# A change to a kernel

A Trainium2 kernel in Tile. Each change is traced through the code before it is run; then its result is given, and at the end why.

## The inputs

From the reference program:

~~~python
D_MODEL = 1024
BATCH = 1
SEQ = 512
DEPTH = 2
GRID_W = 64
CTX_LEN = 256
ROPE_THETA = 10000.0
NORM_EPS = 1e-6
NEG_INF = -1e30
BLOCK = 128
WINDOW = 128
A_HEADS = 8
A_KV_HEADS = 2
A_HEAD_DIM = 64
B_HEADS = 4
B_QK_DIM = 64
B_V_DIM = 2 * B_QK_DIM
A_Q_W = A_HEADS * A_HEAD_DIM
A_KV_W = A_KV_HEADS * A_HEAD_DIM
B_QK_W = B_HEADS * 2 * B_QK_DIM
B_V_W = B_HEADS * B_V_DIM
AB_Q_W = A_Q_W + B_QK_W
AB_IN_W = AB_Q_W + 2 * A_KV_W + B_QK_W + B_V_W
AB_OUT_W = A_Q_W + B_V_W
C_HEADS = 16
C_Q_LORA = 384
C_KV_LORA = 256
C_NOPE = 64
C_ROPE = 32
C_V = 64
C_IN_W = C_Q_LORA + C_KV_LORA + C_ROPE
C_OUT_W = C_HEADS * C_V
FFN_HIDDEN = ((8 * D_MODEL + 3 * 256 - 1) // (3 * 256)) * 256
N_EVEN = (DEPTH + 1) // 2
N_ODD = DEPTH // 2
F32 = jnp.float32
kernel_name = 'hybrid_dit_swa_diff_mla_prefix'
_drawn_inputs = setup_inputs
def setup_inputs(seed: int = 0) -> dict:
    key = jax.random.key(seed)
    ks = jax.random.split(key, 20)
    def nrm(k, shape, scale):
        return jax.random.normal(k, shape, F32) * scale
    d = D_MODEL
    return {
        'x': nrm(ks[0], (BATCH, SEQ, d), 1.0),
        'c': nrm(ks[1], (BATCH, d), 1.0),
        'ctx': nrm(ks[2], (BATCH, CTX_LEN, d), 1.0),
        'c_ctx': nrm(ks[3], (d,), 1.0),
        'ada_w': nrm(ks[4], (DEPTH, d, 6 * d), 0.5 * d ** -0.5),
        'ada_b': nrm(ks[5], (DEPTH, 6 * d), 0.01),
        'norm_g': 1.0 + nrm(ks[6], (DEPTH, 4, d), 0.05),
        'ffn_w13': nrm(ks[7], (DEPTH, d, 2 * FFN_HIDDEN), d ** -0.5),
        'ffn_w2': nrm(ks[8], (DEPTH, FFN_HIDDEN, d), FFN_HIDDEN ** -0.5),
        'ab_w_in': nrm(ks[9], (N_EVEN, d, AB_IN_W), d ** -0.5),
        'ab_w_out': nrm(ks[10], (N_EVEN, AB_OUT_W, d), AB_OUT_W ** -0.5),
        'ab_sink': nrm(ks[11], (N_EVEN, A_HEADS), 0.5),
        'diff_lambda': nrm(ks[12], (N_EVEN, 4, B_QK_DIM), 0.1),
        'diff_subln_g': 1.0 + nrm(ks[13], (N_EVEN, B_V_DIM), 0.05),
        'mla_w_in': nrm(ks[14], (N_ODD, d, C_IN_W), d ** -0.5),
        'mla_q_norm_g': 1.0 + nrm(ks[15], (N_ODD, C_Q_LORA), 0.05),
        'mla_kv_norm_g': 1.0 + nrm(ks[16], (N_ODD, C_KV_LORA), 0.05),
        'mla_wq_b': nrm(ks[17], (N_ODD, C_Q_LORA, C_HEADS * (C_NOPE + C_ROPE)), C_Q_LORA ** -0.5),
        'mla_wkv_b': nrm(ks[18], (N_ODD, C_KV_LORA, C_HEADS * (C_NOPE + C_V)), C_KV_LORA ** -0.5),
        'mla_w_out': nrm(ks[19], (N_ODD, C_OUT_W, d), C_OUT_W ** -0.5),
    }
def setup_inputs(seed=0):
    import zlib
    import numpy as np
    out = dict(_drawn_inputs(seed))
    spreads = {}
    factors = {'ab_sink': 55.296,
     'diff_lambda': 3.827,
     'diff_subln_g': 3.257,
     'mla_q_norm_g': 8.0,
     'mla_kv_norm_g': 3.924}
    for name, (base, spread) in spreads.items():
        noise = np.random.default_rng([zlib.crc32(name.encode()), seed]).standard_normal(out[name].shape)
        drawn = base * np.exp(spread * noise) if base else spread * noise
        out[name] = jnp.asarray(drawn.astype(out[name].dtype))
    for name, factor in factors.items():
        out[name] = (out[name] * factor).astype(out[name].dtype)
    return out
~~~

## The kernel

This version passes the check below. Parts that the changes do not touch are left out, as marked.

~~~python
from contextlib import ExitStack
import numpy as np
import concourse.bass as bass
import concourse.tile as tile
from concourse import mybir
F32 = mybir.dt.float32
F32R = mybir.dt.float32r
BF16 = mybir.dt.bfloat16
AF = mybir.ActivationFunctionType
ALU = mybir.AluOpType
AX = mybir.AxisListType
PSUM = bass.MemoryType.PSUM
DRAM = bass.MemoryType.DRAM
P = 128
D = 1024
NK = D // P
NX = 512
NC = 256
NT = NX + NC
HID = 2816
NF = HID // P
EPS = 1e-6
# ... lines 23 to 25 left out
    parts, at, off = [], {}, 0
# ... lines 27 to 29 left out
        at[name] = (off, a.shape[1])
# ... lines 31 to 41 left out
    return np.concatenate(parts, axis=1), at
def pack_weights(inp):
    parts, at, off = [], {}, 0
# ... lines 45 to 48 left out
        at[name] = (off, a.shape[1])
# ... lines 50 to 93 left out
    return np.stack(out, axis=1).astype(np.float32)
def build(tc, d, cat, wat):
    nc = tc.nc
    top = ExitStack()
    def pool(stack, name, bufs=1, side="left", **kw):
        return stack.enter_context(tc.tile_pool(name=name, bufs=bufs, side=side, reuse_waits="tile", **kw))
    def psum(stack, name, side="left"):
        return stack.enter_context(tc.tile_pool(name=name, bufs=1, side=side, space=PSUM, reuse_waits="tile"))
    def sub(out, a, hi):
        nc.vector.tensor_sub(out, a, hi.bitcast(F32))
    def scale_by(out, a, s):
        nc.gpsimd.tensor_scalar(out, a, s, 1.0, op0=ALU.mult, op1=ALU.mult)
# ... lines 106 to 108 left out
    tiny = pool(top, "tiny", bufs=3)
    wst = pool(top, "wst")
    dram = top.enter_context(tc.tile_pool(name="dram", bufs=1, space=DRAM))
    def ctile(shape, name, dt=F32):
        return cst.tile(shape, dt, tag=name, name=name)
    def small(tag, n=1):
        return tiny.tile([P, 2], F32, tag=tag, name=tag)[:, 0:n]
# ... lines 116 to 121 left out
    ident = ctile([P, P], "ident")
# ... lines 123 to 136 left out
    nhalf = ctile([P, 1], "nhalf")
    nc.gpsimd.memset(nhalf, -0.5)
    ones = ctile([P, 1], "ones")
    nc.gpsimd.memset(ones, 1.0)
    sink = ctile([P, 8], "sink")
# ... lines 142 to 152 left out
    class Ring:
        def __init__(self, *parts):
            self.slots = [(pl, n) for pl, n in parts for _ in range(n)]
            self.at = {}
        def tile(self, shape, dt, tag, name):
            i = self.at[tag] = self.at.get(tag, -1) + 1
            pl, n = self.slots[i % len(self.slots)]
            return pl.tile(shape, dt, tag=tag, name=name, bufs=n)
    def load(src, width, ring=None):
        st = (ring or stage).tile([P, 1024], F32, tag="wst", name="wst")
        nc.sync.dma_start(st[:, 0:width], src)
        return st[:, 0:width]
    def split(wp, st):
        width = st.shape[1]
        h = wp.tile([P, width], F32R, tag="wh", name="wh")
        l = wp.tile([P, width], F32R, tag="wl", name="wl")
        nc.scalar.copy(h, st)
        sub(l, st, h)
        return h, l
    stage = Ring((wst, 3))
    def packed(name, ring=None):
        off, width = wat[name]
        return load(d["wpk"][off:off + P * width].rearrange("(p w) -> p w", p=P), width, ring)
    def unit(wp, name):
        return split(wp, packed(name))
    def mm3_steps(terms, outs, n):
        for k in range(n):
            sh, sl = terms(k)
            for i, (s, m) in enumerate(((sh, 0), (sh, 1), (sl, 0))):
# ... lines 182 to 187 stand in the diff
    def ada_round(l, r, bank, sbt, ring=None):
        acc = bank()
        for k in range(NK):
            st = [load(d["ada_w"][l, k * P:(k + 1) * P, 2048 * r + 1024 * h:2048 * r + 1024 * h + 1024], 1024, ring)
                  for h in range(2)]
            for q in range(4):
                nc.tensor.matmul(acc[32 * q:32 * q + 32, :], scst[:, k, :], st[q // 2][:, 512 * (q % 2):512 * (q % 2) + 512],
                                 start=(k == 0), stop=(k == NK - 1), tile_position=(0, 32 * q))
            yield
        sb = sbt()
        nc.vector.tensor_copy(sb, acc)
        tp = bank()
        for b in range(4):
            nc.tensor.transpose(tp[:, P * b:P * b + P], sb[:, P * b:P * b + P], ident)
        src = tp.rearrange("p (b q r) -> p q b r", b=4, q=4)[:, :, :, 0:2]
        dst = mods[l][:, 16 * r:16 * r + 16, :].rearrange("p (q b) s -> p q b s", q=4)
        bias = adab[:, l, 16 * r:16 * r + 16].rearrange("p (q b) -> p q b", q=4)
        nc.vector.tensor_add(dst, src, bias.unsqueeze(3).to_broadcast([P, 4, 4, 2]))
        def mk(out, chunk, gi, one):
            g = ng[:, l, gi, :].unsqueeze(2).to_broadcast([P, NK, 2])
            nc.vector.scalar_tensor_tensor(out, mods[l][:, 8 * chunk:8 * chunk + 8, :], one, g,
                                           op0=ALU.add, op1=ALU.mult)
        if r == 0:
            mk(amod[l][0], 1, 0, 1.0)
        elif r == 1:
# ... lines 213 to 217 left out
    def steps(gen, n):
        for _ in range(n):
            if next(gen, gen) is gen:
                break
    def gate_rows(l, i, s, ps, dst, tag="nt"):
# ... lines 223 to 229 left out
        nc.scalar.activation(junk, src, AF.Square, scale=float(width) ** -0.5, accum_out=ss)
        nc.gpsimd.tensor_scalar(r, ss, EPS, None, op0=ALU.add)
        nc.gpsimd.tensor_tensor(r, r, nhalf, op=ALU.pow)
# ... lines 233 to 239 left out
        nc.gpsimd.tensor_tensor(r, r, nhalf, op=ALU.pow)
        return r
    def norm_mod(xt, xn, l, i, s, ps, tag, dst, done=None):
# ... lines 243 to 262 left out
    def residual(y, xt, gg, t):
        r = rstd2(y, "re")
        for j, eng in enumerate((nc.gpsimd, nc.vector)):
            c = slice(512 * j, 512 * j + 512)
            nc.vector.scalar_tensor_tensor(t[:, c], y[:, c], r, gg(j), op0=ALU.mult, op1=ALU.mult)
            eng.tensor_add(xt[:, c], xt[:, c], t[:, c])
    xd = [[dram.tile([P, D], F32, tag=f"xd{i}_{t}", name=f"xd{i}_{t}") for t in range(6)] for i in range(3)]
# ... lines 270 to 278 left out
    def halves(hT):
        def x(k):
            return hT[0][:, k, 0:NX], hT[1][:, k, 0:NX]
        def c(k):
            return hT[0][:, k, NX:NT], hT[1][:, k, NX:NT]
        return x, c
    def ktiles(hl, w=P):
        return lambda k: (hl[0][:, w * k:w * k + w], hl[1][:, w * k:w * k + w])
    def make_hT(pl, n=NT):
        return [pl.tile([P, NK, n], F32R, tag=f"hT{i}", name=f"hT{i}") for i in range(2)]
    class PS:
        def __init__(self, pl, bufs):
# ... lines 291 to 296 stand in the diff
    s_kv = ExitStack()
    s_pb = ExitStack()
    s_pa = ExitStack()
    hp = pool(s_pb, "hT_a", side="right")
    hT = make_hT(hp)
    tb = pool(s_pb, "t_b", side="right")
    w_b = pool(s_pb, "w_b", side="right")
    ps_b = psum(s_pb, "ps_big", side="right")
    w_x = pool(s_pa, "w_x", side="right")
    ps_x = psum(s_pa, "ps_x")
    wst_x = pool(s_pa, "wst_x", side="right")
    wring = Ring((w_b, 2), (w_x, 2))
    ring_x = Ring((wst_x, 4))
    bigs = Ring((ps_b, 1), (ps_x, 1))
    s_n = ExitStack()
    tn = pool(s_n, "tn", side="right")
    ring_n = Ring((tn, 7), (wst_x, 4))
    psn = PS(psum(s_n, "psn"), {"nt": 2, "ada": 2})
    def shift_tile():
        return tb.tile([P, NX], F32, tag="ropesh", name="ropesh", bufs=1)
    def blocks(name, scale=None):
        st = packed(name)
        w = st.shape[1] // 2
        res = []
        for j in range(2):
            h, l = (wring.tile([P, 512], F32R, tag=x, name=x)[:, 0:w] for x in ("wh", "wl"))
# ... lines 323 to 334 left out
    with s_n:
# ... lines 336 to 341 left out
        def ada_first(half):
            acc = psn.tile([P, 512], F32, tag="ada", name="ada")
            for k in range(NK):
                st = ring_n.tile([P, 1024], F32, tag="wst", name="wst")
                for q in range(2):
                    c = slice(512 * q, 512 * q + 512)
                    c0 = 1024 * q + 512 * half
# ... lines 349 to 353 left out
            tp = psn.tile([P, 512], F32, tag="ada", name="adat")
            for b in range(4):
                nc.tensor.transpose(tp[:, 64 * b:64 * b + 64], sb[:, P * b:P * b + P], ident[0:64, 0:64])
            src = tp[:, 0:256].rearrange("p (b q r) -> p q b r", b=4, q=2)[:, :, :, 0:2]
# ... lines 358 to 386 left out
    KS, VB = [None] * 5, [None] * 2
    for nm, i in (("KS", 0), ("VA", 0), ("VB", 0), ("VB", 1), ("KS", 1), ("KS", 2), ("KS", 3), ("KS", 4)):
        if nm == "KS":
            KS[i] = kvp.tile([P, 2, NT], F32R, tag=f"KS{i}", name=f"KS{i}")
        elif nm == "VB":
            VB[i] = kvp.tile([P, 2, 6, 256], F32R, tag=f"VB{i}", name=f"VB{i}")
        else:
            VA = kvp.tile([P, 6, 2, 2, 64], F32R, tag="VA", name="VA")
    s_p2 = ExitStack()
    qsp = pool(s_p2, "qs")
    tabs = tb.tile([P, 2, NX], F32, tag="tabs", name="tabs")
    nc.sync.dma_start(tabs, d["tabs"][:, 0:2, :])
    def feat(w):
        big = bigs.tile([P, 1024], F32, tag="big", name="fps")
# ... lines 401 to 403 left out
    def keys(i, w=None):
        big = yield from feat(w or blocks(f"k{i}"))
# ... lines 406 to 408 left out
        for src, c in ((big[:, NX:NT], slice(NX, NT)), (r, slice(0, NX))):
# ... lines 410 to 413 left out
    def queries(i, w=None):
        big = yield from feat(w or blocks(f"q{i}", 0.125))
        rope(big[:, 0:NX], QO[:, i, 0:NX], tabs, 16, shift_tile())
        nc.scalar.copy(QO[:, i, NX:NT], big[:, NX:NT])
    def tok(t, src, slabs, width, n=NK):
# ... lines 419 to 424 left out
    ada = ada_round(0, 1, lambda: ps1.tile([P, 512], F32, tag="nt", name="ada"), shift_tile, ring_x)
# ... lines 426 to 430 left out
    acc = [b[:, c:c + 384] for b in (bigs.tile([P, 1024], F32, tag="big", name="vps") for _ in range(2)) for c in (0, 512)]
    acc += [ps1.tile([P, 512], F32, tag="sm", name="vps")[:, 0:384] for _ in range(2)]
    for k in range(NK):
        steps(ada, 1)
        if k % 2 == 0:
            va = blocks(f"va{k // 2}")
        for t in range(6):
            for i, (a, b) in enumerate(((0, 0), (0, 1), (1, 0))):
                nc.tensor.matmul(acc[t], hT[a][:, k, P * t:P * t + P], va[k % 2][b],
                                 start=(k == 0 and i == 0), stop=(k == NK - 1 and i == 2))
    steps(ada, 99)
    vb = sum((blocks(f"vb{i}") for i in range(2)), [])
    for t in range(6):
        pa = acc[t][:, 0:128].rearrange("p (g d) -> p g d", g=2)
        nc.scalar.copy(VA[:, t, :, 0, :], pa)
        sub(VA[:, t, :, 1, :], pa, VA[:, t, :, 0, :])
        nc.scalar.copy(VB[0][:, 0, t, :], acc[t][:, 128:384])
        sub(VB[0][:, 1, t, :], acc[t][:, 128:384], VB[0][:, 0, t, :])
    for t in range(6):
        ps = ps1.tile([P, 512], F32, tag="sm", name="vps")
        tok(t, hT, vb, 256)(ps[:, 0:256])
        nc.scalar.copy(VB[1][:, 0, t, :], ps[:, 0:256])
        sub(VB[1][:, 1, t, :], ps[:, 0:256], VB[1][:, 0, t, :])
    s_pa.close()
    wring = Ring((w_b, 2))
    bigs = Ring((ps_b, 1))
# ... lines 457 to 463 stand in the diff
    lp = pa.tile([P, 2, 64], F32, tag="p", name="lp", bufs=3)
    nc.vector.tensor_mul(lp, lamv[:, 0:4:2, :], lamv[:, 1:4:2, :])
    le = small("le", 2)
    nc.vector.reduce_sum(le, lp, axis=AX.X)
    nc.scalar.activation(le, le, AF.Exp)
    nc.vector.tensor_sub(nlam, le[:, 1:2], le[:, 0:1])
    nc.vector.tensor_scalar(nlam, nlam, -LAM0, None, op0=ALU.add)
    def stack(f, e, ring):
        q = ring.tile([P, 2, NT], F32R, tag="q" + "ab"[e], name="q" + "ab"[e])
        a, b = slice(64 * e, 64 * e + 64), slice(64 - 64 * e, 128 - 64 * e)
        nc.scalar.copy(q[a, 0, :], QO[a, f, :])
        nc.gpsimd.tensor_sub(q[a, 1, :], QO[a, f, :], q[a, 0, :].bitcast(F32))
        move(q[b], q[a])
        return q[:, 0, :], q[:, 1, :]
    def qk(out, q, ks, t, k0, k1, extra=()):
        nc.tensor.matmul(out, q[0][:, P * t:P * t + P], ks[:, k0:k1], start=True, stop=False)
        nc.tensor.matmul(out, q[1][:, P * t:P * t + P], ks[:, k0:k1], start=False, stop=not extra)
        for n, (o, m) in enumerate(extra):
            nc.tensor.matmul(o, identb, m, start=False, stop=(n == len(extra) - 1))
    def exp_max(ps, p, total, tag="mx"):
        mx = small(tag)
        nc.vector.reduce_max(mx, ps, axis=AX.X, negate=True)
        nc.scalar.activation(p, ps, AF.Exp, bias=mx, accum_out=total)
    def softmax(ps, p):
        sm = small("sum")
        exp_max(ps, p, sm)
        nc.vector.reciprocal(sm, sm)
        return sm
    def transposed(blocks, ps, ptp):
        n = len(blocks)
        tp = ps.tile([P, 512], F32, tag="tp", name="tp")
        for b, a in enumerate(blocks):
            nc.tensor.transpose(tp[:, P * b:P * b + P], a, ident)
        h = ptp.tile([P, 512], F32R, tag="pth", name="pth")[:, 0:P * n]
        l = ptp.tile([P, 512], F32R, tag="ptl", name="ptl")[:, 0:P * n]
        nc.scalar.copy(h, tp[:, 0:P * n])
        sub(l, tp[:, 0:P * n], h)
        return h, l
    def fold(pv, n, dst, r0):
        o = 64 - r0
        nc.scalar.copy(dst, pv[o:o + 64, 0:n])
        nc.vector.tensor_add(dst, pv[r0:r0 + 64, 0:n], dst)
# ... lines 506 to 654 stand in the diff
    qring = Ring((qsp, 1))
    def rest():
# ... lines 657 to 704 stand in the diff
        nc.scalar.copy(T[0][:, i:i + n, :, c], src)
        sub(T[1][:, i:i + n, :, c], src, T[0][:, i:i + n, :, c])
    def wino_first(H, T, t):
        c = slice(P * t, P * t + P)
        wino_put(T, 0, 2, c, H[:, 0:8, c].rearrange("p (a k) t -> p a k t", a=2))
    def wino_rest(H, T, t, tmp):
        b11, b21 = H[:, 0:4, P * t:P * t + P], H[:, 4:8, P * t:P * t + P]
        b12, b22 = H[:, 0:4, P * t + 256:P * t + 384], H[:, 4:8, P * t + 256:P * t + 384]
        c = slice(P * t, P * t + P)
        def one(i, a, b, eng):
            x = tmp.tile([P, 4, P], F32, tag="hf", name="hf", bufs=2)
# ... lines 716 to 718 left out
        if T[0].shape[1] == 8:
            wino_put(T, 7, 1, c, b12.unsqueeze(1))
        wino_put(T, 2, 1, c, b22.unsqueeze(1))
        t1 = one(3, b12, b11, nc.gpsimd)
        one(5, b22, b12, nc.gpsimd)
        t2 = one(4, b22, t1, nc.vector)
        one(6, b21, t2, nc.vector)
    def out_proj(l, src, names, xsrc, xdst, T, order, stack, g0=None):
        wo = pool(stack, f"w_o{l}", bufs=8)
        to = pool(stack, f"t_o{l}", bufs=2)
# ... lines 729 to 763 left out
            y = pso.tile([P, 1024], F32, tag="big", name="y")
# ... lines 765 to 783 left out
    class Ffn:
        def __init__(self, l, stack, name, ps, nw=8, tail_pool=None):
            self.l, self.ps, self.nw = l, ps, nw
            self.tp = tail_pool or pool(stack, name + "t")
            self.wp = pool(stack, name + "w")
            self.fp = pool(stack, name)
        def t(self, shape, tag, bufs, dt=F32):
            pl = self.tp if tag in ("yc", "S", "nh", "yx") else self.wp if tag in ("wh", "wl") else self.fp
            return pl.tile(shape, dt, tag=tag, name=tag, bufs=bufs)
# ... lines 793 to 919 left out
            def copy(ps):
                e = self.t([P, 256], "E", 6)
                nc.scalar.copy(e, ps)
                return e
# ... lines 924 to 1014 left out
    def make_T(pl, n):
        return [pl.tile([P, n, 4, 256], F32R, tag=f"T{m}", name=f"T{m}") for m in range(2)]
    def make_h(pl, tag, n):
        return [pl.tile([P, NK, n], F32R, tag=f"{tag}{m}", name=f"h{m}") for m in range(2)]
    s_t = ExitStack()
    tpool = pool(s_t, "T", side="right")
    T = make_T(tpool, 7)
# ... lines 1022 to 1080 left out
        tp = psf.tile([P, 512], F32, tag=tag, name="ltp")
# ... lines 1082 to 1093 left out
        ps = psf.tile([P, 512], F32, tag=tags[0], name="kvps")
# ... lines 1095 to 1099 left out
    def scratch():
        return lat.tile([P, 512], F32, tag="ln", name="ln", bufs=2)
    def kv_lat_x(p):
# ... lines 1103 to 1108 left out
        if 6 <= p < 10:
            kv_lat(p - 6, scratch, "yy")
        if p == 10:
            k = krT[:, 0:NX]
            rope(k, k, tabm[0:32], 8, scratch()[0:32])
            key_rope(slice(0, NX))
            pss = [psf.tile([P, 512], F32, tag="y", name="qps") for _ in range(4)]
            for k in range(NK):
# ... lines 1117 to 1119 left out
                for t in range(4):
                    for n, (a, b) in enumerate(((0, 0), (0, 1), (1, 0))):
                        nc.tensor.matmul(pss[t][:, 0:384], hx3[a][:, k, P * t:P * t + P], w[b],
                                         start=(k == 0 and n == 0), stop=(k == NK - 1 and n == 2))
            for t in range(4):
                lat_T(t, pss[t], col("qg"), qT, 3, 0, scratch, "y")
    yc = fc.c_pass(hc, kv_lat_x)
    s_fc.close()
    s_l1 = ExitStack()
    s_ma = ExitStack()
    kqp = pool(s_ma, "kq", bufs=2)
    w1p = pool(s_ma, "w_n1", bufs=1)
    kv_x = lambda k: tuple(kvT[m][:, k, 0:NX] for m in range(2))
# ... lines 1133 to 1139 stand in the diff
        scaled(RQ[:, 0, :], RQ[:, 1, :], rq)
        return RQ
    def scaled(hi, lo, a):
# ... lines 1143 to 1149 stand in the diff
        for e in range(2):
            r = 64 * (p % 2) + 32 * e
# ... lines 1152 to 1158 stand in the diff
        nc.scalar.copy(K[:, 0, 0, c], ps)
        sub(K[:, 1, 0, c], ps, K[:, 0, 0, c])
        move(K[0:64, :, 1, c], K[64:128, :, 0, c])
        for e in range(2):
            move(K[64:96, :, e, c], KR[:, :, c])
        return K
    def early(tag):
        return psf.tile([P, 512], F32, tag=tag, name="early")
# ... lines 1167 to 1176 stand in the diff
    for t in (4, 5):
        kv_lat(t, lambda: fc.t([P, 512], "nh", 2), "Ay")
# ... lines 1179 to 1185 stand in the diff
    OT = o1.tile([P, 8, NX], F32, tag="OT", name="OT")
    wp = pool(s_ma, "w_n", bufs=3, side="right")
    vp = pool(s_ma, "v1", bufs=2, side="right")
    pp1 = pool(s_ma, "pp1", bufs=6, side="right")
    pt1 = pool(s_ma, "pt1", bufs=3, side="right")
# ... lines 1191 to 1253 stand in the diff
    tpool = pool(s_t, "T1")
    T = make_T(tpool, 8)
    g0 = tpool.tile([P, 2, NX], F32, tag="g0", name="g0")
    s_o = ExitStack()
    out_proj(1, OT, d["mla_w_out"], lambda t: xd[1][t], lambda t: xd[2][t], T, (0, 1, 2, 3), s_o, g0)
    s_o.close()
    s_l1.close()
    s_f = ExitStack()
    ff = Ffn(1, s_f, "fx1", ffn_psum(s_f, 1), nw=6)
    def finish_x1(t, xt, xn):
        for j in range(2):
            c = slice(512 * j, 512 * j + 512)
            nc.sync.dma_start(d["out"][P * t:P * t + P, c], xt[:, c])
    ff.x_pass(T, lambda t: xd[2][t], finish_x1, pool(s_f, "w2_1"), g0=g0)
    s_f.close()
    s_t.close()
    top.close()
def kernel(**inputs):
    import concourse.bacc as bacc
    from concourse.bass_utils import run_bass_kernel_spmd
# ... lines 1274 to 1289 left out
~~~

## The check

Each version is built for the chip and then run in the instruction-level simulator with its race detector on. The run must end, and the outputs must be finite and agree with the reference within bounds. A version can fail by a data race, a semaphore race, a deadlock, NaN or inf, wrong values, a read of memory that it has not written, or a refusal by the build. The simulator fills memory that was never written with NaN and refuses most reads of bytes that still belong to an earlier tile. Tile gives a tile its slot at its first write; tiles of one tag take their slots in the order in which the code first writes them, while other ready work may be reordered; a deadlock over slots is found when the kernel is built.

## Change 1, to the kernel above

~~~diff
--- before.py
+++ after.py
@@ -182,6 +182,16 @@
                 for ps, mov in outs:
                     nc.tensor.matmul(ps, s, mov(k)[m], start=(k == 0 and i == 0), stop=(k == n - 1 and i == 2))
             yield
+    def mm3_hold(terms, outs, n):
+        for k, _ in enumerate(mm3_steps(terms, outs, n)):
+            if k < n - 1:
+                yield
+    def whole(gen):
+        while True:
+            try:
+                next(gen)
+            except StopIteration as e:
+                return e.value
     def mm3(terms, outs, n):
         for _ in mm3_steps(terms, outs, n):
             pass
@@ -291,6 +301,12 @@
             self.pl, self.bufs = pl, bufs
         def tile(self, shape, dt, tag, name):
             return self.pl.tile(shape, dt, tag=tag, name=name, bufs=self.bufs[tag])
+    class PS2:
+        def __init__(self, tags):
+            self.tags = tags
+        def tile(self, shape, dt, tag, name):
+            pl, n = self.tags[tag]
+            return pl.tile(shape, dt, tag=tag, name=name, bufs=n)
     s_l0 = ExitStack()
     qo = pool(s_l0, "qo")
     QO = qo.tile([P, 8, NT], F32, tag="QO", name="QO")
@@ -457,7 +473,8 @@
     ps_sc = psum(s_p2, "ps_sc")
     s_a = ExitStack()
     pa = pool(s_a, "p_a")
-    ps2 = PS(psum(s_a, "ps_tp"), {"tp": 2})
+    pstp = psum(s_p2, "ps_tp")
+    ps2 = PS2({"tp": (pstp, 2)})
     nlam = ctile([P, 1], "nlam")
     lamv = pa.tile([P, 4, 64], F32, tag="p", name="lamv", bufs=3)
     nc.sync.dma_start(lamv.rearrange("p a b -> p (a b)"), d["diff_lambda"].to_broadcast([P, 256]))
@@ -506,149 +523,146 @@
     def evacuate(tp, hi, lo):
         nc.scalar.copy(hi, tp)
         sub(lo, tp, hi)
-    def head_a(h, q):
-        g = h // 4
-        ks = KS[0][:, g, :]
-        va = [VA[:, t, g].rearrange("p a b -> p (a b)") for t in range(6)]
-        for sc in sct:
-            nc.tensor.matmul(sc[:, 768:769], ident, sink[:, h:h + 1], start=True, stop=True)
-        ptc = None
-        def soft(i):
+    class HeadA:
+        def __init__(self, h, q):
+            self.h, self.q, self.r0 = h, q, 64 * (h % 2)
+            self.ks = KS[0][:, h // 4, :]
+            self.va = [VA[:, t, h // 4].rearrange("p a b -> p (a b)") for t in range(6)]
+            self.p = {}
+        def sinks(self, sc):
+            nc.tensor.matmul(sc[:, 768:769], ident, sink[:, self.h:self.h + 1], start=True, stop=True)
+        def scores(self, i):
             j0, j1 = max(0, i - 1), min(3, i + 1)
             L = P * (j1 - j0 + 1)
             a0 = 512 - L
             ps = sct[i % 2]
+            if i < 2:
+                self.sinks(ps)
             extra = []
             if i > 0:
                 extra.append((ps[:, a0:a0 + P], mleft))
             if i < 3:
                 extra.append((ps[:, 512 - P:512], mright))
-            qk(ps[:, a0:512], q, ks, i, P * j0, P * j1 + P, extra)
-            qk(ps[:, 512:768], q, ks, i, NX, NT)
+            qk(ps[:, a0:512], self.q, self.ks, i, P * j0, P * j1 + P, extra)
+            qk(ps[:, 512:768], self.q, self.ks, i, NX, NT)
             p = pa.tile([P, 644], F32, tag="p", name="p", bufs=3)
             r = softmax(ps[:, a0:769], p[:, 0:L + 257])
             scale_by(p[:, 0:L + 256], p[:, 0:L + 256], r)
-            return p, j0, L
-        def flip(i, p, j0, L):
+            self.p[i] = p, j0, L
+        def context(self, c):
+            if c == 0:
+                self.pc = pa.tile([P, 644], F32, tag="p", name="pc", bufs=3)
+            ps = sct[c]
+            qk(ps[:, 512:768], self.q, self.ks, 4 + c, NX, NT)
+            o = self.pc[:, 257 * c:257 * c + 257]
+            r = softmax(ps[:, 512:769], o)
+            scale_by(o[:, 0:256], o[:, 0:256], r)
+        def flip(self, i):
+            if i == 0:
+                self.ptc = [pa.tile([P, 2, NX], F32R, tag=f"ptc{m}", name=f"ptc{m}") for m in range(2)]
+            p, j0, L = self.p.pop(i)
             n = L // P
             b0 = 2 * j0 + i + 1
-            to = [w[:, b0:b0 + 2 * n - 1:2, :] for w in ptw], [w[:, :, P * i:P * i + P] for w in ptc]
+            to = [w[:, b0:b0 + 2 * n - 1:2, :] for w in ptw], [w[:, :, P * i:P * i + P] for w in self.ptc]
             cuts = (0, n, n + 2)
+            src = []
             for part in range(2):
                 if part == 0 or n == 3:
                     tp = ps2.tile([P, 512], F32, tag="tp", name="tp")
                     o = cuts[part]
-                w = slice(P * (cuts[part] - o), P * (cuts[part + 1] - o))
                 for b in range(cuts[part], cuts[part + 1]):
                     nc.tensor.transpose(tp[:, P * (b - o):P * (b - o) + P], p[:, P * b:P * b + P], ident)
-                evacuate(tp[:, w].rearrange("p (b q) -> p b q", q=P), *to[part])
-        def soft_context(c):
-            ps = sct[c]
-            qk(ps[:, 512:768], q, ks, 4 + c, NX, NT)
-            o = pc[:, 257 * c:257 * c + 257]
-            r = softmax(ps[:, 512:769], o)
-            scale_by(o[:, 0:256], o[:, 0:256], r)
-        t0, t1 = soft(0), soft(1)
-        fill(FILL[0])
-        yield
-        ptc = [pa.tile([P, 2, NX], F32R, tag=f"ptc{m}", name=f"ptc{m}") for m in range(2)]
-        flip(0, *t0)
-        fill(FILL[3])
-        t2 = soft(2)
-        flip(1, *t1)
-        fill(FILL[4])
-        t3 = soft(3)
-        fill(FILL[5])
-        flip(2, *t2)
-        pc = pa.tile([P, 644], F32, tag="p", name="pc", bufs=3)
-        soft_context(0)
-        fill(FILL[6])
-        flip(3, *t3)
-        fill(FILL[7])
-        soft_context(1)
-        fill(FILL[8])
-        yield
-        pv = ps2.tile([P, 512], F32, tag="tp", name="pva")
-        for c in range(2):
-            for n in range(2):
-                nc.tensor.matmul(pv, va[4 + c], ptc[n][:, c, :], start=(c == 0 and n == 0), stop=False)
-        for j in range(4):
-            b0, b1 = 3 * j + (j == 0), 3 * j + 3 - (j == 3)
-            for n in range(2):
-                nc.tensor.matmul(pv[:, P * (b0 - 2 * j - 1):P * (b1 - 2 * j - 1)], va[j], ptw[n][:, b0:b1, :],
-                                 start=False, stop=(j == 3 and n == 1))
-        r0 = 64 * (h % 2)
-        fold(pv, NX, QO[r0:r0 + 64, h // 2, 0:NX], r0)
-        fill(FILL[1])
-        hl = [pa.tile([P, 2, NX], F32R, tag=f"ptc{m}", name=f"ptc{m}")[:, 0, :] for m in range(2)]
-        tp = ps2.tile([P, 512], F32, tag="tp", name="tp")
-        for c in range(2):
-            for t in range(2):
-                nc.tensor.transpose(tp[:, 256 * c + P * t:256 * c + P * t + P], pc[:, 257 * t + P * c:257 * t + P * c + P], ident)
-        evacuate(tp, *hl)
-        fill(FILL[2])
-        pv = ps2.tile([P, 512], F32, tag="tp", name="pva")
-        for c in range(2):
-            for n in range(2):
-                nc.tensor.matmul(pv[:, 0:NC], va[4 + c], hl[n][:, 256 * c:256 * c + 256],
-                                 start=(c == 0 and n == 0), stop=(c == 1 and n == 1))
-        fold(pv, NC, QO[r0:r0 + 64, h // 2, NX:NT], r0)
-        yield
-    def head_b(h, qs):
-        s1 = tiny.tile([P, 8], F32, tag="s1", name="s1", bufs=2)
-        def combine(p1, p2, t, s2):
+                src.append(tp[:, P * (cuts[part] - o):P * (cuts[part + 1] - o)].rearrange("p (b q) -> p b q", q=P))
+            for a, t in zip(src, to):
+                evacuate(a, *t)
+        def values(self):
+            pv = ps2.tile([P, 512], F32, tag="tp", name="pva")
+            for c in range(2):
+                for n in range(2):
+                    nc.tensor.matmul(pv, self.va[4 + c], self.ptc[n][:, c, :], start=(c == 0 and n == 0), stop=False)
+            for j in range(4):
+                b0, b1 = 3 * j + (j == 0), 3 * j + 3 - (j == 3)
+                for n in range(2):
+                    nc.tensor.matmul(pv[:, P * (b0 - 2 * j - 1):P * (b1 - 2 * j - 1)], self.va[j], ptw[n][:, b0:b1, :],
+                                     start=False, stop=(j == 3 and n == 1))
+            fold(pv, NX, QO[self.r0:self.r0 + 64, self.h // 2, 0:NX], self.r0)
+        def context_flip(self):
+            self.hl = [pa.tile([P, 2, NX], F32R, tag=f"ptc{m}", name=f"ptc{m}")[:, 0, :] for m in range(2)]
+            tp = ps2.tile([P, 512], F32, tag="tp", name="tp")
+            for c in range(2):
+                for t in range(2):
+                    nc.tensor.transpose(tp[:, 256 * c + P * t:256 * c + P * t + P],
+                                        self.pc[:, 257 * t + P * c:257 * t + P * c + P], ident)
+            evacuate(tp, *self.hl)
+        def context_values(self):
+            pv = ps2.tile([P, 512], F32, tag="tp", name="pva")
+            for c in range(2):
+                for n in range(2):
+                    nc.tensor.matmul(pv[:, 0:NC], self.va[4 + c], self.hl[n][:, 256 * c:256 * c + 256],
+                                     start=(c == 0 and n == 0), stop=(c == 1 and n == 1))
+            fold(pv, NC, QO[self.r0:self.r0 + 64, self.h // 2, NX:NT], self.r0)
+    class HeadB:
+        def __init__(self, h, qs):
+            self.h, self.qs = h, qs
+            self.s1 = tiny.tile([P, 8], F32, tag="s1", name="s1", bufs=2)
+            self.sq = pb.tile([P, NT], F32, tag="sq", name="sq", bufs=2)
+            self.o = QO[:, 4 + h, :]
+            self.p, self.hl = [], {}
+        def scores(self, t, mid):
+            k0 = 0 if t < 4 else NX
+            pm = []
+            s2 = small("s2")
+            for m in range(2):
+                ks = KS[1 + self.h][:, m, :]
+                ps = sct[m]
+                if t < 4:
+                    qk(ps[:, 0:NX], self.qs[m], ks, t, 0, NX)
+                qk(ps[:, NX:NT], self.qs[m], ks, t, NX, NT)
+                p = pb.tile([P, 768], F32, tag=("p", "p2")[m], name="p", bufs=(9, 3)[m])
+                exp_max(ps[:, k0:NT], p[:, k0:NT], (self.s1[:, t:t + 1], s2)[m], "mxb")
+                pm.append(p[:, k0:NT])
+                if m == 0:
+                    mid()
             c = small("cf")
             nc.vector.reciprocal(s2, s2)
-            nc.gpsimd.tensor_scalar(c, s2, s1[:, t:t + 1], nlam, op0=ALU.mult, op1=ALU.mult)
-            if t == 3:
-                nc.vector.scalar_tensor_tensor(p1, p2, c, p1, op0=ALU.mult, op1=ALU.add)
+            nc.gpsimd.tensor_scalar(c, s2, self.s1[:, t:t + 1], nlam, op0=ALU.mult, op1=ALU.mult)
+            if t in COMB[self.h > 0]:
+                nc.vector.scalar_tensor_tensor(pm[0], pm[1], c, pm[0], op0=ALU.mult, op1=ALU.add)
             else:
-                scale_by(p2, p2, c)
-                nc.gpsimd.tensor_add(p1, p1, p2)
-        o = QO[:, 4 + h, :]
-        sq = pb.tile([P, NT], F32, tag="sq", name="sq", bufs=2)
-        for pr in range(3):
-            k0 = NX if pr == 2 else 0
-            pts = []
-            for t in (2 * pr, 2 * pr + 1):
-                pm = []
-                s2 = small("s2")
-                for m in range(2):
-                    ks = KS[1 + h][:, m, :]
-                    ps = sct[m]
-                    if pr < 2:
-                        qk(ps[:, 0:NX], qs[m], ks, t, 0, NX)
-                    qk(ps[:, NX:NT], qs[m], ks, t, NX, NT)
-                    p = pb.tile([P, 768], F32, tag=("p", "p2")[m], name="p", bufs=(9, 3)[m])
-                    exp_max(ps[:, k0:NT], p[:, k0:NT], (s1[:, t:t + 1], s2)[m], "mxb")
-                    pm.append(p[:, k0:NT])
-                combine(pm[0], pm[1], t, s2)
-                pts.append(pm[0])
-            yield
-            pv = ps2.tile([P, 512], F32, tag="pv", name="pvb")
-            nj = (NT - k0) // P
-            for j in range(0, nj, 2):
-                hh, ll = transposed([p[:, P * i:P * i + P] for i in (j, j + 1) for p in pts], ps2, ptr)
-                for i in range(2):
-                    for n, (a, b) in enumerate(((0, hh), (0, ll), (1, hh))):
-                        nc.tensor.matmul(pv[:, 0:256], VB[h // 2][:, a, k0 // P + j + i, P * (h % 2):P * (h % 2) + P], b[:, 256 * i:256 * i + 256],
-                                         start=(j + i == 0 and n == 0), stop=(j + i == nj - 1 and n == 2))
-            c0 = 256 * pr
-            nc.scalar.copy(o[:, c0:c0 + 256], pv[:, 0:256])
-            nc.scalar.activation(sq[:, c0:c0 + 256], pv[:, 0:256], AF.Square)
-        ms = ps2.tile([P, 512], F32, tag="tp", name="ms")
-        for t in range(6):
-            nc.tensor.matmul(ms[:, t:t + 1], sq[:, P * t:P * t + P], ones, start=True, stop=True)
-        r = tiny.tile([P, 8], F32, tag="tiny8", name="tiny8")[:, 0:6]
-        nc.vector.scalar_tensor_tensor(r, s1[:, 0:6], EPS * P, s1[:, 0:6], op0=ALU.mult, op1=ALU.mult)
-        nc.vector.tensor_add(r, r, ms[:, 0:6])
-        nc.vector.tensor_scalar(r, r, 1.0 / P, None, op0=ALU.mult)
-        nc.gpsimd.tensor_tensor(r, r, nhalf.to_broadcast([P, 6]), op=ALU.pow)
-        for t0, t1 in ((0, 4), (4, 6)):
-            rb = ps2.tile([P, 512], F32, tag="pv", name="rb")
+                scale_by(pm[1], pm[1], c)
+                nc.gpsimd.tensor_add(pm[0], pm[0], pm[1])
+            self.p.append(pm[0])
+        def flip(self, j):
+            pr, b = min(j // 3, 2), 2 * (j % 3)
+            self.hl[j] = transposed([p[:, P * i:P * i + P] for i in (b, b + 1) for p in self.p[2 * pr:2 * pr + 2]], ps2, ptr)
+        def values(self, j):
+            pr, b = min(j // 3, 2), 2 * (j % 3)
+            nj, k0 = ((6, 0), (6, 0), (2, 4))[pr]
+            if b == 0:
+                self.pv = ps2.tile([P, 512], F32, tag="pv", name="pvb")
+            hh, ll = self.hl.pop(j)
+            for i in range(2):
+                for n, (a, x) in enumerate(((0, hh), (0, ll), (1, hh))):
+                    nc.tensor.matmul(self.pv[:, 0:256], VB[self.h // 2][:, a, k0 + b + i, P * (self.h % 2):P * (self.h % 2) + P],
+                                     x[:, 256 * i:256 * i + 256], start=(b + i == 0 and n == 0), stop=(b + i == nj - 1 and n == 2))
+            if b + 2 == nj:
+                c = slice(256 * pr, 256 * pr + 256)
+                nc.scalar.copy(self.o[:, c], self.pv[:, 0:256])
+                nc.scalar.activation(self.sq[:, c], self.pv[:, 0:256], AF.Square)
+        def squares(self):
+            self.ms = ps2.tile([P, 512], F32, tag="tp", name="ms")
+            for t in range(6):
+                nc.tensor.matmul(self.ms[:, t:t + 1], self.sq[:, P * t:P * t + P], ones, start=True, stop=True)
+            r = self.r = tiny.tile([P, 8], F32, tag="tiny8", name="tiny8")[:, 0:6]
+            nc.vector.scalar_tensor_tensor(r, self.s1[:, 0:6], EPS * P, self.s1[:, 0:6], op0=ALU.mult, op1=ALU.mult)
+            nc.vector.tensor_add(r, r, self.ms[:, 0:6])
+            nc.vector.tensor_scalar(r, r, 1.0 / P, None, op0=ALU.mult)
+            nc.gpsimd.tensor_tensor(r, r, nhalf.to_broadcast([P, 6]), op=ALU.pow)
+        def norm(self, t0, t1):
+            rb = ps2.tile([P, 512], F32, tag="tp", name="rb")
             for t in range(t0, t1):
-                nc.tensor.transpose(rb[:, P * (t - t0):P * (t - t0) + P], r[:, t:t + 1].to_broadcast([P, P]), ident)
-            oo = o[:, P * t0:P * t1]
+                nc.tensor.transpose(rb[:, P * (t - t0):P * (t - t0) + P], self.r[:, t:t + 1].to_broadcast([P, P]), ident)
+            oo = self.o[:, P * t0:P * t1]
             nc.vector.scalar_tensor_tensor(oo, oo, g08, rb[:, 0:P * (t1 - t0)], op0=ALU.mult, op1=ALU.mult)
     sct = [ps_sc.tile([P, 1024], F32, tag=f"sc{i}", name=f"sc{i}") for i in range(2)]
     ptw = [pa.tile([P, 12, P], F32R, tag=f"ptw{m}", name=f"ptw{m}") for m in range(2)]
@@ -657,48 +671,77 @@
         for i in range(4):
             yield from keys(1 + i)
             yield from queries(4 + i)
-    def fill(n):
-        if n:
-            last = next(i for i in reversed(nc.cur_bb.bb.instructions) if i.engine == mybir.EngineType.PE)
-            with tc.issue_after(last):
-                steps(filler, n)
-    FILL = (2, 0, 0, 3, 1, 0, 1, 1, 0)
+    ORDER_A = "S0 x S1 v t S2 x x F0 w S3 x F1 x C0 F2 x C1 x F3 x"
     filler = rest()
-    prev = iter(())
-    qa = stack(0, 0, qring)
-    for f in range(4):
-        qb = stack(f, 1, qring)
-        for e in range(2):
-            g = head_a(2 * f + e, (qa, qb)[e])
-            next(g)
-            next(prev, None)
-            if e == 1 and f < 3:
-                qa = stack(f + 1, 0, qring)
-            next(g)
+    prev = None
+    def run_a(word, new, old):
+        for w in word.split():
+            k, n = w[0], int(w[1:] or 0)
+            if k == "x":
+                steps(filler, 1)
+            elif k.isupper():
+                {"S": new.scores, "C": new.context, "F": new.flip}[k](n)
+            elif old:
+                {"v": old.values, "t": old.context_flip, "w": old.context_values}[k]()
+    with tc.manual_schedule(engines={mybir.EngineType.PE}):
+        q = stack(0, 0, qring)
+        for h in range(8):
+            g = HeadA(h, q)
+            if h < 7:
+                q = stack((h + 1) // 2, (h + 1) % 2, qring)
+            run_a(ORDER_A if h else ORDER_A.replace("x", "", 1), g, prev)
             prev = g
-    next(prev)
-    steps(filler, 999)
-    s_a.close()
+        steps(filler, 999)
     s_pb.close()
     pb = pool(s_p2, "p_b", side="right")
-    qring = Ring((qsp, 1), (pool(s_p2, "qs_b"), 1))
+    pst = psum(s_p2, "ps_t")
+    ps2 = PS2({"tp": (pstp, 2), "pv": (pst, 1), "ada": (pst, 1)})
     ptr = Ring((pb, 4))
-    ps2 = PS(psum(s_p2, "ps_t"), {"tp": 3, "pv": 1})
-    ada = (x for l, r in ((0, 2), (1, 0), (1, 1))
-           for x in ada_round(l, r, lambda: ps2.tile([P, 512], F32, tag="tp", name="ada"),
-                              lambda: pb.tile([P, 512], F32, tag="adasb", name="adasb", bufs=1)))
-    prev = None
-    for h in range(4):
-        g = head_b(h, [stack(4 + h, m, qring) for m in range(2)])
-        for _ in range(3):
-            next(g)
-            if prev is not None and prev is not g:
-                next(prev, None)
+    COMB = ((0, 1, 3), (3,))
+    FIRST = (" v| t", " w|", "|", "f0 a|f1 v0", "a|f2 v1 a", "a|v2 a")
+    ORDER = ("f3 a|f4 v3", "f5 v4|v5 a", "f6 a|v6 s", "f0 a|f1 v0", "|f2 v1 a", "|v2 a n")
+    LAST = "f3 f4 v3 f5 a v4 f6 v5 a v6 a s a n"
+    def run_first(word, new, old):
+        if word.startswith(" "):
+            run_a(word, None, old)
+        else:
+            run(word, new, None)
+    def run(word, new, old):
+        for w in word.split():
+            if w == "a":
+                steps(ada, 1)
+            elif w == "s":
+                if old:
+                    old.squares()
+            elif w == "n":
+                if old:
+                    old.norm(0, 4)
+                    old.norm(4, 6)
+            else:
+                x = new if w[1] in "012" else old
+                if x:
+                    (x.flip if w[0] == "f" else x.values)(int(w[1]))
+    with tc.manual_schedule(engines={mybir.EngineType.PE}):
+        qs = [stack(4, m, qring) for m in range(2)]
+        for h in range(4):
+            g = HeadB(h, qs)
+            for t in range(6):
+                a, b = (ORDER if h else FIRST)[t].split("|")
+                f = run if h else run_first
+                g.scores(t, lambda: f(a, g, prev))
+                f(b, g, prev)
+                if h == 0 and t == 1:
+                    s_a.close()
+                    qring = Ring((pool(s_p2, "qs_b"), 1), (qsp, 1))
+                    ring_a = Ring((pool(s_p2, "wst_a"), 4))
+                    ada = (x for l, r in ((0, 2), (1, 0), (1, 1))
+                           for x in ada_round(l, r, lambda: ps2.tile([P, 512], F32, tag="ada", name="ada"),
+                                              lambda: pb.tile([P, 512], F32, tag="adasb", name="adasb", bufs=1), ring_a))
+                if h < 3 and t == 2:
+                    qs = [stack(5 + h, m, qring) for m in range(2)]
             prev = g
-            steps(ada, 2)
-    for _ in prev:
-        pass
-    steps(ada, 99)
+        run(LAST, None, prev)
+        steps(ada, 99)
     s_p2.close()
     s_kv.close()
     def wino_put(T, i, n, c, src):
@@ -1133,7 +1176,7 @@
     kv_c = lambda k: tuple(kvT[m][:, k, NX:NT] for m in range(2))
     q_x = lambda k: tuple(qT[m][:, k, :] for m in range(2))
     def mla_rope(g, wp, ps):
-        mm3(ktiles(unit(wp, f"qr{g}")), [(ps, q_x)], 3)
+        yield from mm3_hold(ktiles(unit(wp, f"qr{g}")), [(ps, q_x)], 3)
         rq = scratch()
         rope(ps, rq, tabm, 8, scratch())
         RQ = kqp.tile([P, 2, NX], F32R, tag="RQ", name="RQ")
@@ -1143,7 +1186,7 @@
         nc.scalar.mul(hi, a, MLA_SCALE)
         nc.vector.scalar_tensor_tensor(lo, a, MLA_SCALE, hi.bitcast(F32), op0=ALU.mult, op1=ALU.subtract)
     def mla_queries(p, wp, ps, RQ):
-        mm3(ktiles(unit(wp, f"qn{p}")), [(ps, q_x)], 3)
+        yield from mm3_hold(ktiles(unit(wp, f"qn{p}")), [(ps, q_x)], 3)
         Q = kqp.tile([P, 2, 2, NX], F32R, tag="Q", name="Q")
         scaled(Q[:, 0, 0, :], Q[:, 1, 0, :], ps)
         move(Q[0:64, :, 1, :], Q[64:128, :, 0, :])
@@ -1152,7 +1195,7 @@
             move(Q[64:96, :, e, :], RQ[r:r + 32])
         return Q
     def mla_keys(p, wp, ps, parts, K=None):
-        mm3(ktiles(unit(wp, f"kn{p}")), parts, 2)
+        yield from mm3_hold(ktiles(unit(wp, f"kn{p}")), parts, 2)
         c = slice(NX if parts[0][1] is kv_c else 0, NX if parts[-1][1] is kv_x else NT)
         if K is None:
             K = kqp.tile([P, 2, 2, NT], F32R, tag="K", name="K")
@@ -1167,10 +1210,10 @@
     KQ = []
     for p in range(2):
         ps = early("C")
-        KQ.append([mla_keys(p, w1p, ps, [(ps, kv_x)])])
-    RQ = mla_rope(0, w1p, early("C"))
+        KQ.append([whole(mla_keys(p, w1p, ps, [(ps, kv_x)]))])
+    RQ = whole(mla_rope(0, w1p, early("C")))
     for p in range(2):
-        KQ[p].append(mla_queries(p, w1p, early("C"), RQ))
+        KQ[p].append(whole(mla_queries(p, w1p, early("C"), RQ)))
     tail = fc.tail(1, yc, lambda t: xd[0][4 + t], finish_c0)
     for t in range(2):
         tail(t)
@@ -1179,7 +1222,7 @@
     key_rope(slice(NX, NT))
     for p in range(2):
         ps = early("A")[:, 0:NC]
-        mla_keys(p, w1p, ps, [(ps, kv_c)], KQ[p][0])
+        whole(mla_keys(p, w1p, ps, [(ps, kv_c)], KQ[p][0]))
     s_f.close()
     s_t.close()
     o1 = pool(s_l1, "o1", side="right")
@@ -1191,63 +1234,95 @@
     psb = PS(psum(s_ma, "ps_n"), {"sc": 2, "pv": 1, "tp": 2, "ada": 1})
     def mla_values(g):
         w = unit(wp, f"kv{g}")
-        V = vp.tile([P, 6, 4, 2, 64], F32R, tag="V", name="V")
+        V[g] = vp.tile([P, 6, 4, 2, 64], F32R, tag="V", name="V")
         for t in range(6):
             ps = psb.tile([P, 512], F32, tag="tp", name="vps")
             mm3(lambda k: tuple(kvT[m][:, k, P * t:P * t + P] for m in range(2)),
                 [(ps[:, 0:256], ktiles(w, 256))], 2)
             v = ps[:, 0:256].rearrange("p (h d) -> p h d", h=4)
-            nc.scalar.copy(V[:, t, :, 0, :], v)
-            sub(V[:, t, :, 1, :], v, V[:, t, :, 0, :])
-        return V
-    def mla_proj(p):
-        if p % 2 == 0:
-            state["V"] = mla_values(p // 2)
-            if p:
-                state["RQ"] = mla_rope(p // 2, wp, psb.tile([P, 512], F32, tag="tp", name="qrps"))
-        if p < 2:
-            K, Q = KQ[p]
-        else:
-            big = psb.tile([P, 1024], F32, tag="sc", name="knps")
-            K = mla_keys(p, wp, big[:, 0:NT], [(big[:, 0:NX], kv_x), (big[:, NX:NT], kv_c)])
-            Q = mla_queries(p, wp, psb.tile([P, 512], F32, tag="tp", name="qnps"), state["RQ"])
-        return K, Q, state["V"]
-    def mla_head(h, K, Q, V):
-        e = h % 2
-        r0 = 64 * e
-        for pr in range(2):
-            pts = []
-            for i in (2 * pr, 2 * pr + 1):
-                ps = psb.tile([P, 1024], F32, tag="sc", name="scm")
-                for n, (a, b) in enumerate(((0, 0), (0, 1), (1, 0))):
-                    for k0, k1 in ((0, NX), (NX, NT)):
-                        nc.tensor.matmul(ps[:, k0:k1], Q[0:96, a, e, P * i:P * i + P], K[0:96, b, e, k0:k1],
-                                         start=(n == 0), stop=(n == 2))
-                p = pp1.tile([P, 768], F32, tag="p", name="p")
-                r = softmax(ps[:, 0:NT], p)
-                scale_by(p, p, r)
-                pts.append(p)
-            pv = psb.tile([P, 512], F32, tag="pv", name="pvm")
-            for j in range(0, 6, 2):
-                hl = transposed([p[:, P * c:P * c + P] for c in (j, j + 1) for p in pts], psb, pt1)
-                for c in range(2):
-                    for n in range(2):
-                        nc.tensor.matmul(pv[:, 0:256], V[:, j + c, h % 4].rearrange("p a b -> p (a b)"),
-                                         hl[n][:, 256 * c:256 * c + 256],
-                                         start=(j + c == 0 and n == 0), stop=(j + c == 5 and n == 1))
-            fold(pv, 256, OT[r0:r0 + 64, h // 2, 256 * pr:256 * pr + 256], r0)
-    state = {}
-    ada = (x for r in (2,) for x in ada_round(1, r, lambda: psb.tile([P, 512], F32, tag="ada", name="ada"),
-                                                lambda: scratch()))
-    nxt = mla_proj(0)
-    for p in range(8):
-        cur = nxt
-        if p < 7:
-            nxt = mla_proj(p + 1)
-        for e in range(2):
-            mla_head(2 * p + e, *cur)
-            steps(ada, 2)
-    steps(ada, 99)
+            nc.scalar.copy(V[g][:, t, :, 0, :], v)
+            sub(V[g][:, t, :, 1, :], v, V[g][:, t, :, 0, :])
+            yield
+    def next_keys(p):
+        big = psb.tile([P, 1024], F32, tag="sc", name="knps")
+        K = yield from mla_keys(p, wp, big[:, 0:NT], [(big[:, 0:NX], kv_x), (big[:, NX:NT], kv_c)])
+        KQ.append([K])
+        yield
+    def next_rope(g):
+        RQs[g] = yield from mla_rope(g, wp, psb.tile([P, 512], F32, tag="tp", name="qrps"))
+        yield
+    def next_queries(p):
+        Q = yield from mla_queries(p, wp, psb.tile([P, 512], F32, tag="tp", name="qnps"), RQs[p // 2])
+        KQ[p].append(Q)
+        yield
+    class HeadM:
+        def __init__(self, h):
+            self.h, self.e, self.r0 = h, h % 2, 64 * (h % 2)
+            self.K, self.Q = KQ[h // 2]
+            self.p, self.hl = [], {}
+        def scores(self, i):
+            K, Q, e = self.K, self.Q, self.e
+            ps = psb.tile([P, 1024], F32, tag="sc", name="scm")
+            for n, (a, b) in enumerate(((0, 0), (0, 1), (1, 0))):
+                for k0, k1 in ((0, NX), (NX, NT)):
+                    nc.tensor.matmul(ps[:, k0:k1], Q[0:96, a, e, P * i:P * i + P], K[0:96, b, e, k0:k1],
+                                     start=(n == 0), stop=(n == 2))
+            p = pp1.tile([P, 768], F32, tag="p", name="p")
+            r = softmax(ps[:, 0:NT], p)
+            scale_by(p, p, r)
+            self.p.append(p)
+        def flip(self, j):
+            pr, b = j // 3, 2 * (j % 3)
+            self.hl[j] = transposed([p[:, P * c:P * c + P] for c in (b, b + 1) for p in self.p[2 * pr:2 * pr + 2]], psb, pt1)
+        def values(self, j):
+            pr, b = j // 3, 2 * (j % 3)
+            if b == 0:
+                self.pv = psb.tile([P, 512], F32, tag="pv", name="pvm")
+            hl = self.hl.pop(j)
+            for c in range(2):
+                for n in range(2):
+                    nc.tensor.matmul(self.pv[:, 0:256], V[self.h // 4][:, b + c, self.h % 4].rearrange("p a b -> p (a b)"),
+                                     hl[n][:, 256 * c:256 * c + 256],
+                                     start=(b + c == 0 and n == 0), stop=(b + c == 5 and n == 1))
+            if b == 4:
+                fold(self.pv, 256, OT[self.r0:self.r0 + 64, self.h // 2, 256 * pr:256 * pr + 256], self.r0)
+    ORDER_M = "S0 f3 x S1 f4 v3 S2 f5 v4 x v5 f0 S3 f1 v0 x f2 v1 x v2 x"
+    FIRST_M = "S0 u u S1 u u S2 u u f0 S3 f1 v0 x f2 v1 x v2 x x"
+    MORE = ("rrru", "uuuuu", "kkqa", "qqaaa", "kkqrr", "qqruu", "kkquu", "qquu", "kkqrr", "qqruu", "kkquu", "qquu",
+            "kkqa", "qqaa", "aa", "")
+    V, RQs = {}, {}
+    def chain(gens):
+        for g in gens:
+            yield from g
+    more = {
+        "u": chain(mla_values(g) for g in range(4)),
+        "r": chain(next_rope(g) for g in range(1, 4)),
+        "k": chain(next_keys(p) for p in range(2, 8)),
+        "q": chain(next_queries(p) for p in range(2, 8)),
+        "a": ada_round(1, 2, lambda: psb.tile([P, 512], F32, tag="ada", name="ada"), scratch),
+    }
+    prev = None
+    def run_m(word, new, old, x):
+        x = iter(x)
+        for w in word.split():
+            k = next(x, "") if w == "x" else w[0]
+            if k in more:
+                steps(more[k], 1)
+            elif k == "S":
+                new.scores(int(w[1]))
+            elif k:
+                y = new if w[1] in "012" else old
+                if y:
+                    (y.flip if k == "f" else y.values)(int(w[1]))
+        for k in x:
+            steps(more[k], 1)
+    with tc.manual_schedule(engines={mybir.EngineType.PE}):
+        for h in range(16):
+            g = HeadM(h)
+            run_m(ORDER_M if h else FIRST_M, g, prev, MORE[h])
+            prev = g
+        run_m("f3 f4 v3 f5 v4 v5", None, prev, "")
+        steps(more["a"], 99)
     s_ma.close()
     s_m.close()
     s_t = ExitStack()
~~~

### Trace

1. Hunks in order.
- `mm3_hold` yields after every k but the last. `whole` drains a generator and returns its value.
- `PS2` maps a tag to a pool and a count.
- `ps_tp` moves to `s_p2` (tag tp, 2 banks).
- `head_a` and `head_b` become `HeadA`, `HeadB`, and rb moves from tag pv to tp.
- The drivers use `tc.manual_schedule(engines={PE})`. `p_b` opens before `s_a` closes. `ps_t` holds pv 1 and ada 1. `qs_b` and `wst_a` open at head 0, t = 1.
- `mla_rope`, `mla_queries`, `mla_keys` become generators, and early callers wrap them in `whole`.
- `mla_head` becomes `HeadM`, driven by `ORDER_M` and `MORE`. `psb` stays `{"sc": 2, "pv": 1, "tp": 2, "ada": 1}`.

2. PSUM in layer 0. With `ps_big` open: sct 2 x 2 banks, tp 2, big 2, so 8. After `s_pb.close()`: 4 + 2 + pv 1 + ada 1 = 8. Both totals fit.

3. SBUF change. The old peak over the common left side is hT 49152 + ropesh, tabs and kr 8192 + w_b 8192 = 65536, plus p_a about 28256 (p 3 x 2592, ptc 8192, ptw 12288). The new right side is p_b: (9 + 3 + 2) x 3072 + 2048 + 16384 = 61440. Beside p_a that is smaller. After `s_a.close()`, qs_b 12288 + wst_a 16384 = 28672, and 61440 + 28672 = 90112, below 65536 + 28256 = 93792. The new phases stay under a peak already carried.

4. HeadA, tag p, 3 slots, five tiles a head. Does S2 take the previous pc too early? The sequence is `S0 x S1 v t S2`: `t` transposes the old pc before S2. S3 needs p0, and F0 precedes it; C0 needs p1, and F1 precedes it. The next S0 and S1 need p2 and p3, flipped by F2 and F3. The slots rotate without a wait on later PE work.

5. HeadA, tags ptc0 and ptc1, 1 slot each. F0 comes before `w`, and `w` reads hl, which occupies the slot that F0's evacuation wants. F0's transposes hold one tp bank; the other serves pv of `w` once t's bank has been evacuated into hl. The matmuls of `w` need nothing from F0's evacuation, so they run and release hl. The copies are on ACT and DVE, outside the manual order. This is tight but not cyclic.

6. Sinks. `if i < 2: self.sinks(ps)` writes column 768 before `qk(ps[:, 512:768]...)`. The later start=True matmuls clear bits over the bank but not data, as the Trainium skill's PSUM page says, so the sink value survives for i = 2, 3 and both contexts. The previous head's C0 and C1 are before the new S0.

7. HeadB. For h = 0 the words " v", " t", " w" finish HeadA 7 by t = 1, and only then `s_a.close()` runs. `f0` at t = 3 reads p[0:2], both present. For j = 6, `min(j // 3, 2)` = 2, b = 0, and VB indices are 4 and 5. Tag p has 9 slots; index 6h+3 reuses the old p0, flipped long before. `squares` follows `v6`, and `norm` follows `squares`. Tag ada with 1 slot is released by the copy to sb before the transpose tile takes it. `stack(5 + h, ...)` at t = 2 alternates qs_b and qs, and the replaced q has no reader left.

8. Layer 1 generators. `mm3_steps` yields once per k. `next_queries` (n = 3) therefore takes three steps: k = 0, k = 1, then k = 2 with the evacuation. `next_rope` is also three steps and `next_keys` two. The psum tiles of `next_queries` and `next_rope` both carry tag "tp", and each is first written at step 1 and readable only after step 3. The question is how many tp banks stay held between steps.

9. First trips. h = 0, `MORE[0]` = "rrru": rope 1 opens and finishes while f2 uses the other tp bank. h = 1, "uuuuu": each value step finishes its own tile. h = 2, "kkqa": queries 2 step 1 holds one tp bank to h = 3 "qqaaa", where f3 has the second bank; q then completes. The held keys tile in "sc" sits across S1 and S2 at h = 2, but slots come from a free pool, so S2 takes S1's slot after its exp.

10. Middle trip, h = 4, `MORE[4]` = "kkqrr". The five x positions are: after f3 (k), after v4 (k), after v0 (q), after v1 (r), after v2 (r).
- x3: queries 3 step 1 writes tp bank A, k = 0 only.
- f2 uses bank B and is evacuated to pth and ptl.
- x4: rope 2 step 1 writes bank B, k = 0.
- x5: rope 2 step 2, k = 1.
At the end of head 4 both banks hold unfinished accumulations: queries 3 lacks k = 1 and k = 2, rope 2 lacks k = 2.

11. h = 5, `MORE[5]` = "qqruu", order `S0 f3 x S1 f4 v3 S2 f5 v4 x v5 ...`. S0 uses sc. Then `old.flip(3)` calls `transposed(..., psb, pt1)`, whose `ps.tile([P, 512], F32, tag="tp", name="tp")` needs a tp bank for its first PE write. Bank A is released only after queries 3 step 3, at the second x; bank B only after rope 2 step 3, at the third x. Both stand after f3 in the code.

12. Could the scheduler pull those matmuls ahead? The whole loop stands in `with tc.manual_schedule(engines={mybir.EngineType.PE})`, whose name and argument fix PE to code order; its implementation is not printed. In that order f3 waits for a bank, and the instructions that would free one wait behind f3 on the same queue. No other engine can release either bank, since their readers need the completed sums. The cycle is closed.

13. Remaining places. V[2] starts at h = 5 after head 3's last values ran in h = 4; V[3] starts at h = 9 after head 7's. K, Q and RQ reuse their two slots after their last readers. KQ[3] is complete by the end of h = 5, in time for head 6. `MORE[8]` = "kkqrr" repeats step 10's trap for h = 9.

14. Weighing. The layer 0 places close. The tp shortage at head 5's f3 does not depend on timing: two slots, two open accumulations and a third taker ahead of both completions in PE order. The only escape would be a manual schedule that still reorders PE. The forecast is a slot deadlock, found when the kernel is built.

Verdict before the run: it deadlocks (chance of passing: 12 in 100).

### Result

The version deadlocked.

~~~text
DeadlockException: Deadlock detected!
Tile K_13472 (needed by I-13477, InstDMACopy from kernel.py::107) is waiting for a slot of tag 'K' (without tag= or offset=, a tile's tag is its name) of pool 'kq' (bufs=2); all of that tag's slots are held by K_12735, K_13095.
Tile wh_13401 (needed by I-13403, InstTensorCopy from kernel.py::169) is waiting for a slot of tag 'wh' (without tag= or offset=, a tile's tag is its name) of pool 'w_n' (bufs=3); all of that tag's slots are held by wh_13147, wh_13170, wh_13346.
Tile wst_13885 (needed by I-13886, InstDMACopy from kernel.py::163) is waiting for a slot of tag 'wst' (without tag= or offset=, a tile's tag is its name) of pool 'wst' (bufs=3); all of that tag's slots are held by wst_13399, wst_13522, wst_13762.
Tile tp_13200 (needed by I-13201, InstMatmult from kernel.py::513) is waiting for a slot of tag 'tp' (without tag= or offset=, a tile's tag is its name) of pool 'ps_n' (bufs=2); all of that tag's slots are held by qnps_13144, qrps_13167.
If the tiles on a line above must be live at the same time, raise bufs= for their tag or give some of them another tag.
  line 1361, in kernel: with tile.TileContext(nc, schedule_with_timeline_sim=True) as tc:
~~~

## Trying a fix

Steps 10 and 11 of the trace found this fault. Tile tp_13200 of `transposed` waits in `ps_n` (2 slots) behind qnps_13144 and qrps_13167, the half-summed queries 3 and rope 2. The K, wh and wst lines likely follow from that stall. `MORE[8]` and `MORE[9]` repeat it.

~~~diff
--- before.py
+++ after.py
@@ -1289,5 +1289,5 @@
     ORDER_M = "S0 f3 x S1 f4 v3 S2 f5 v4 x v5 f0 S3 f1 v0 x f2 v1 x v2 x"
     FIRST_M = "S0 u u S1 u u S2 u u f0 S3 f1 v0 x f2 v1 x v2 x x"
-    MORE = ("rrru", "uuuuu", "kkqa", "qqaaa", "kkqrr", "qqruu", "kkquu", "qquu", "kkqrr", "qqruu", "kkquu", "qquu",
+    MORE = ("rrru", "uuuuu", "kkqa", "qqaaa", "kkrrr", "qqquu", "kkquu", "qquu", "kkrrr", "qqquu", "kkquu", "qquu",
             "kkqa", "qqaa", "aa", "")
     V, RQs = {}, {}
~~~

Ropes 2 and 3 now open and finish inside heads 4 and 8; queries 3 and 5 open and finish inside heads 5 and 9. At most one `tp` bank stays half-summed, so each flip has the other. Step counts are unchanged, and queries 3 and 5 read RQs[1] and RQs[2], complete by then. No space is added. The remaining risk is a second fault, such as a race or a read order in layer 0 or 1, that the deadlock hid. Chance of passing: 84 in 100.

The patched version passed the check.

The pass confirms that the regrouped `MORE` breaks the cycle for the check; the patched version was not run on a chip. The patch cures the fault and keeps the generators and the fixed PE order. It moves the first step of queries 3 and 5 out of heads 4 and 8, so that they are no longer open together with ropes 2 and 3. Both pairs of strings were changed in the same run and no build had reached the second, so the need for the second pair rests on the count of slots, not on a message. The printed code shows no further place to mend.

## Why change 1 failed

A PSUM tile keeps its slot until its sum is complete and read, and a PE queue held to code order cannot reach the matmuls that complete it from behind a transpose that waits for such a slot. The slot count comes from the code; the fixed order is inferred from the call's name and the result. Before the change, `mm3` ran each sum to its end in one call, and no `manual_schedule` fixed PE's order.

On a chip. The build stops while the instructions are being ordered, so no program exists and nothing reaches a chip.

The trace in hindsight. The forecast before the run was right: steps 10 and 11 decided it, and both hold. Step 12 rested on the meaning of `manual_schedule`, whose implementation is not printed; the deadlock supports that reading. Step 13's repeat at `MORE[8]` follows from the same count, but no build reached it before it was mended. The pass of the patched version, with the layer 0 loops left as they were, bears out the conclusion of steps 5 and 7 that those places close.

To carry over. When a generator that accumulates in PSUM is spread over interleaved steps under a fixed PE order, list at every tile request which slots of its tag are held by unfinished accumulations, across loop trips too. If all are held and their last matmuls come later in code than PE's first write of the new tile, the build deadlocks.
